# A change to a kernel

A Trainium2 kernel in raw Bass. Each change is traced through the code before it is run; then its result is given, and at the end why.

## The inputs

From the reference program:

~~~python
D_MODEL = 1024
BATCH = 1
SEQ = 512
DEPTH = 2
DEC_BATCH = 1
DEC_SEQ = 256
PAST_LEN = 128
GRID_W = 64
N_BRANCH = 3
BRANCH_WIDTH = D_MODEL // 2
ROPE_THETA = 10000.0
EPS = 1e-6
NEG = -1e30
A_QK_DIM = 64
A_V_DIM = 2 * A_QK_DIM
A_HEADS = BRANCH_WIDTH // A_V_DIM
A_QK_WIDTH = 2 * A_HEADS * A_QK_DIM
Q_BLOCK = 128
B_HEAD_DIM = 64
B_HEADS = BRANCH_WIDTH // B_HEAD_DIM
NA_KH = 8
NA_KW = 16
C_GROUPS = ((128, 1), (512, 4), (2048, 16))
C_HEAD_DIM = 128
C_HEADS_PER_GROUP = BRANCH_WIDTH // C_HEAD_DIM
C_HEADS = len(C_GROUPS) * C_HEADS_PER_GROUP
C_QKV_WIDTH = C_HEADS * C_HEAD_DIM
C_QBLOCK = 64
COL_A_Q = 0
COL_A_K = COL_A_Q + A_QK_WIDTH
COL_A_V = COL_A_K + A_QK_WIDTH
COL_B_Q = COL_A_V + BRANCH_WIDTH
COL_B_K = COL_B_Q + BRANCH_WIDTH
COL_B_V = COL_B_K + BRANCH_WIDTH
COL_C_Q = COL_B_V + BRANCH_WIDTH
COL_C_K = COL_C_Q + C_QKV_WIDTH
COL_C_V = COL_C_K + C_QKV_WIDTH
COL_Z = COL_C_V + C_QKV_WIDTH
COL_G = COL_Z + N_BRANCH * BRANCH_WIDTH
def setup_inputs(seed: int = 0) -> dict:
    key = jax.random.key(seed)
    ks = jax.random.split(key, 22)
    f32 = jnp.float32
    def nrm(k, shape, s):
        return jax.random.normal(k, shape, f32) * s
    def gain(k, shape):
        return 1.0 + 0.02 * jax.random.normal(k, shape, f32)
    return {
        'x_prompt': nrm(ks[0], (BATCH, SEQ, D_MODEL), 1.0),
        'x_sample': nrm(ks[1], (DEC_BATCH, DEC_SEQ, D_MODEL), 1.0),
        'c_prompt': nrm(ks[2], (BATCH, D_MODEL), 1.0),
        'c_sample': nrm(ks[3], (DEC_BATCH, D_MODEL), 1.0),
        'ln_g': gain(ks[4], (DEPTH, D_MODEL)),
        'w_ada': nrm(ks[5], (DEPTH, D_MODEL, 3 * D_MODEL), D_MODEL ** -0.5),
        'b_ada': nrm(ks[6], (DEPTH, 3 * D_MODEL), 0.02),
        'w_in': nrm(ks[7], (DEPTH, D_MODEL, IN_WIDTH), D_MODEL ** -0.5),
        'qn_a': gain(ks[8], (DEPTH, A_QK_DIM)),
        'kn_a': gain(ks[9], (DEPTH, A_QK_DIM)),
        'lam_q1': nrm(ks[10], (DEPTH, A_QK_DIM), 0.1),
        'lam_k1': nrm(ks[11], (DEPTH, A_QK_DIM), 0.1),
        'lam_q2': nrm(ks[12], (DEPTH, A_QK_DIM), 0.1),
        'lam_k2': nrm(ks[13], (DEPTH, A_QK_DIM), 0.1),
        'subln_a': gain(ks[14], (DEPTH, A_V_DIM)),
        'qn_b': gain(ks[15], (DEPTH, B_HEAD_DIM)),
        'kn_b': gain(ks[16], (DEPTH, B_HEAD_DIM)),
        'rpb_b': nrm(ks[17], (DEPTH, B_HEADS, 2 * NA_KH - 1, 2 * NA_KW - 1), 0.1),
        'qn_c': gain(ks[18], (DEPTH, C_HEAD_DIM)),
        'kn_c': gain(ks[19], (DEPTH, C_HEAD_DIM)),
        'w_br': nrm(ks[20], (DEPTH, N_BRANCH, BRANCH_WIDTH, D_MODEL), BRANCH_WIDTH ** -0.5),
        'w_out': nrm(ks[21], (DEPTH, D_MODEL, D_MODEL), D_MODEL ** -0.5),
    }
def setup_inputs(seed=0):
    import zlib
    import numpy as np
    out = dict(_drawn_inputs(seed))
    spreads = {}
    factors = {'ln_g': 6.128,
     'qn_a': 8.0,
     'kn_a': 8.0,
     'lam_q1': 8.0,
     'lam_k1': 8.0,
     'lam_q2': 16.746,
     'lam_k2': 4.44,
     'subln_a': 8.0,
     'qn_b': 8.0,
     'kn_b': 8.0,
     'rpb_b': 8.0,
     'qn_c': 8.0,
     'kn_c': 8.0}
    for name, (base, spread) in spreads.items():
        noise = np.random.default_rng([zlib.crc32(name.encode()), seed]).standard_normal(out[name].shape)
        drawn = base * np.exp(spread * noise) if base else spread * noise
        out[name] = __import__('jax').numpy.asarray(drawn.astype(out[name].dtype))
    for name, factor in factors.items():
        out[name] = (out[name] * factor).astype(out[name].dtype)
    return out
~~~

## The kernel

This version passes the check below. Parts that the changes do not touch are left out, as marked.

~~~python
from contextlib import ExitStack
import math
import numpy as np
import concourse.bass as bass
from concourse import mybir
F32 = mybir.dt.float32
F32R = mybir.dt.float32r
BF16 = mybir.dt.bfloat16
U16 = mybir.dt.uint16
ALU = mybir.AluOpType
ACT = mybir.ActivationFunctionType
AX = mybir.AxisListType
P = 128
D = 1024
DEPTH = 2
SEQ, DEC = 512, 256
TOK = SEQ + DEC
KC = D // P
BW = D // 2
HK = BW // P
TILES = TOK // P
GRID_W = 64
NA_KH, NA_KW = 8, 16
EPS = 1e-6
NEG = -1e30
LOWEST = -3.0e38
GROUPS = ((0, SEQ // P, SEQ), (SEQ // P, DEC // P, DEC))
COLS = ((0, SEQ), (SEQ, DEC))
SEGMENTS = ((0, 0, 256), (0, 256, 256), (1, SEQ, 256))
HEADS = 4
NG = dict(A=1, B=1, C=3)
SEGS = dict(A=4, B=4, C=2)
PIECE = 1536
RING = 4
ADA = 3 * P
ADA_GROUPS = (8, 3)
ROW_GAIN = dict(A=0, B=256, C=512)
ROW_LAM = 768
COL_LN, COL_ADA, COL_SUB, NCOLS = 0, 8, 56, 57
FIRST = 16
BY_POOL = (2, 5, 7)
BY_DVE = (0, 1, 3, 4, 6)
RPB_PAD = 64
RPB_HEAD = (2 * NA_KH - 1) * (2 * NA_KW - 1)
RPB_ALL = RPB_HEAD + 2 * RPB_PAD
RP = 7 * 31 + 32
RS = 3 * 31 + 64 + 2
def layer_units(l):
    out, ada = [], [("a", l, e) for e in range(ADA_GROUPS[l])]
    def head(kind, h, g=0, middle=False):
        for t in range(TILES):
            out.append(("q", l, kind, h, g, t))
            if t == 1 and middle and len(ada) > 3:
                out.append(ada.pop(0))
    def gates_and_merge(kind):
        out.extend(("z", l, kind, n) for n in range(8))
        for n in range(16):
            out.extend((("g", l, kind, n), ("b", l, kind, n)))
# ... lines 59 to 74 left out
LAYER_UNITS = [layer_units(l) for l in range(DEPTH)]
UNITS = [u for units in LAYER_UNITS for u in units]
AT = {u: n for n, u in enumerate(UNITS)}
# ... lines 78 to 93 left out
OPENED = [opened(u) for u in UNITS]
ATT = [a for a in OPENED if a is not None]
AT_TILE = {a: n for n, a in enumerate(OPENED)}
ATT_AT = {a: n for n, a in enumerate(ATT)}
assert len(ATT) == len(set(ATT)) == DEPTH * 3 * HEADS * TILES
def turned_events():
    out = []
    for n, u in enumerate(UNITS):
        if n >= 3 and OPENED[n - 3] is not None and OPENED[n - 3][1] == "A":
            out.append(("y", OPENED[n - 3]))
        if n >= 2 and UNITS[n - 2][0] in "qa":
            out.append(("t", UNITS[n - 2]))
    return out
TURNED = turned_events()
TURNED_BEFORE = {e: (TURNED[n - 1] if n else None) for n, e in enumerate(TURNED)}
def pieces_of(u):
    if u[0] == "q":
        return [("q", *u[1:5], half) for half in range(2)]
    if u[0] == "a":
        return [u]
    return [({"g": "m", "b": "m"}.get(u[0], u[0]), *u[1:-1], u[-1] // 2)]
FIRST_USE, LAST_USE = {}, {}
# ... lines 116 to 119 left out
PIECES = list(FIRST_USE)
SLOT_OF, BEFORE_IN_SLOT = {}, {}
# ... lines 122 to 125 left out
WIDTH = dict(q=PIECE, z=D, m=PIECE, o=D, a=2 * PIECE)
STORED = {p: n for n, p in enumerate(p for p in PIECES if p[0] != "a")}
def split_slots():
    out, before = {}, -1
    for n, p in enumerate(PIECES):
        if p[0] == "a" or n < 2:
            continue
        free = LAST_USE[BEFORE_IN_SLOT[p]] if BEFORE_IN_SLOT[p] else -1
        before = max(before + 1, min(free + 3, FIRST_USE[p] - 3))
        assert free < before < FIRST_USE[p] - 1, (p, free, before, FIRST_USE[p])
        out[before] = p
    return out
SPLIT_IN = split_slots()
SPLIT_ORDER = PIECES[:2] + [SPLIT_IN[n] for n in sorted(SPLIT_IN)]
class Tally:
    def __init__(self, sem, events, unit=1):
        self.sem, self.unit = sem, unit
        self.order = list(events)
        self.value = {e: unit * (n + 1) for n, e in enumerate(self.order)}
        self.told = 0
    def at(self, event):
        return self.sem, self.value[event]
    def inc(self, event):
        assert self.order[self.told] == event, (self.order[self.told], event)
        self.told += 1
        return self.sem, self.unit
def build(nc, x_in, c_in, w, w_mod, w_first, rows, cols, ada_first, rpb, ident_in, sum_in, rope_a, rope_c, mask_c, mask_s, mask_b, lam_c, y):
    ctx = ExitStack()
    with ctx:
        place = [16512]
        t_at = {}
        def sb(name, shape, dt=F32, offset=None):
            size = int(np.prod(shape[1:])) * (2 if dt == U16 else 4)
            at = place[0] if offset is None else offset
            t = nc.alloc_sbuf_tensor_at(name, shape, dt, offset=at)
            if offset is None:
                place[0] += -(-size // 32) * 32
            t_at[name] = at
            return t
# ... lines 165 to 188 left out
        rel_p = sb("rel_p", [P, 2, RP], F32, slot2)
        rel_s = sb("rel_s", [P, 2, RS], F32, slot2 + 4 * 2 * 256)
        bias = [sb(f"bias{b}", [P, 2, 256], F32, slot2 + 4 * (2 * (256 + 160) + 512 * b)) for b in range(4)]
        assert 2 * (256 + 160) + 2048 <= 3 * TOK + 9 * P
# ... lines 193 to 240 left out
        def pt(name, banks):
            return ctx.enter_context(nc.psum_tensor(name, [P, banks * 512], F32))
# ... lines 243 to 247 left out
        def sem(name):
            return ctx.enter_context(nc.semaphore(name))
        def tally(name, events, unit=1):
            return Tally(sem(name), events, unit)
        layers = range(DEPTH)
        items = [u for u in UNITS if u[0] == "q"]
# ... lines 254 to 258 left out
        halves = [(l, n) for l in range(DEPTH) for n in range(2 * KC)]
        consts_in = sem("consts_in")
        ones_set = sem("ones_set")
        silu_step = sem("silu_step")
        c_ready = sem("c_ready")
        x_loaded = sem("x_loaded")
        c_loaded = sem("c_loaded")
        first_in = [sem(f"first_in{i}") for i in range(4)]
        first_done = tally("first_done", range(4))
        first_copied = tally("first_copied", range(4))
        first_turned = sem("first_turned")
        first_summed = sem("first_summed")
        params_in = tally("params_in", layers, unit=32)
        rel_p_in = tally("rel_p_in", [(l, h) for l in layers for h in range(HEADS)], unit=16 * 8)
        rel_s_in = tally("rel_s_in", [(l, h) for l in layers for h in range(HEADS)], unit=16 * 4)
        y_kept = [tally(f"y_kept{b}", [(l, f) for l in layers for f in range(b, KC, 2)], unit=16) for b in range(2)]
        x_old_in = [tally(f"x_old_in{b}", [(l, f) for l in layers for f in range(b, KC, 2)], unit=16)
# ... lines 276 to 291 left out
        lam_ready = tally("lam_ready", layers)
        xn_ready = tally("xn_ready", [(l, seg, k) for l in layers for seg in range(3) for k in BY_DVE])
        pool_xn_ready = tally("pool_xn_ready", [(l, seg, k) for l in layers for seg in range(3) for k in BY_POOL])
        h_ready = tally("h_ready", [(l, seg, k) for l in layers for seg in range(3) for k in BY_POOL])
        pool_lo_ready = tally("pool_lo_ready", [(l, seg, k) for l in layers for seg in range(3) for k in BY_POOL])
        hi_ready = tally("hi_ready", [(l, seg, k) for l in layers for seg in range(3) for k in range(KC)])
        lo_ready = tally("lo_ready", [(l, seg, k) for l in layers for seg in range(3) for k in BY_DVE])
        out_hi_ready = tally("out_hi_ready", [(l, k) for l in layers for k in range(KC)])
        out_lo_ready = tally("out_lo_ready", [(l, k) for l in layers for k in range(KC)])
# ... lines 301 to 321 left out
        weight_ready = tally("weight_ready", ATT)
        bias_ready = tally("bias_ready", bias_parts)
        pt_ready = tally("pt_ready", ATT)
        pt_act = tally("pt_act", ATT)
# ... lines 326 to 336 left out
        def group_of(t):
            return 0 if t < GROUPS[0][1] else 1
        ROPE = dict(A=(cos_a, 32), C=(cos_c, 64))
        def bank_of(u):
            return (AT[u] % 2) * 512
        def tile_of(kind, h, g, part, t):
            if kind == "C" and g == 2:
                return own_v[:, t % 5, :] if part == 2 else own_qk[:, t % 2, part, :]
            b = 2 if kind == "C" and g == 1 else h % 2
            return qkv[b][:, part, t * P:(t + 1) * P]
        def keys_of(kind, t):
            return 256 if kind == "B" else GROUPS[group_of(t)][2]
        def near_blocks(t):
            return (t, t + 1) if t < 3 else (0, 3)
        def bias_part(t):
            return 0 if t < 3 else t - 2
        def blocks(kind, t):
            g0, n, keys = GROUPS[group_of(t)]
            if kind == "A":
                return [(b * P, 0, g0 + b, slice(0, P)) for b in range(n)]
            if kind == "B":
                tiles = near_blocks(t) if t < 4 else (4, 5)
                return [(m * 512 + b * P, 0, vt, slice(64 * m, 64 * m + 64))
                        for m in range(2) for b, vt in enumerate(tiles)]
            return ([(b * P, 0, g0 + b, slice(0, P)) for b in range(n)]
                    + [(keys + (g - 1) * P, g, t, slice(0, P)) for g in (1, 2)])
        def near(n):
            first = AT[LAYER_UNITS[UNITS[n][1]][0]]
            back = [n - i if n - i >= first else None for i in range(4)]
            return (*(None if i is None else OPENED[i] for i in back),
                    *(None if i is None else UNITS[i] for i in back[1:]))
        block = ctx.enter_context(nc.Block())
        @block.sync
        def _(sp):
            for i in range(4):
                sp.dma_start(first_ada[i][:], w_first[i]).then_inc(first_in[i], 16)
            for p in PIECES:
                b = SLOT_OF[p]
                if BEFORE_IN_SLOT[p]:
                    sp.wait_ge(*proj_ready.at(UNITS[LAST_USE[BEFORE_IN_SLOT[p]]]))
                if p[0] == "a":
                    sp.dma_start(w_ada[b][:], w_mod[sum(ADA_GROUPS[:p[1]]) + p[2]]).then_inc(*w_in[b].inc(p))
                else:
                    sp.dma_start(w_raw[b][:, 0:WIDTH[p[0]]], w[STORED[p], :, 0:WIDTH[p[0]]]).then_inc(*w_in[b].inc(p))
        @block.gpsimd
        def _(pool):
            pool.memset(ones[:], 1.0).then_inc(ones_set, 1)
            pool.memset(eps[:], EPS).then_inc(ones_set, 1)
            pool.memset(c_wide[:], 0.0).then_inc(ones_set, 1)
            def low_part(p):
                b, n = SLOT_OF[p], WIDTH[p[0]]
                pool.wait_ge(*w_hi_ready.at(p))
                pool.tensor_tensor(w_lo[b][:, 0:n], w_raw[b][:, 0:n], w_hi[b][:, 0:n].bitcast(F32),
                                   ALU.subtract).then_inc(*w_lo_ready.inc(p))
            def biases(l, h):
                for part, last in enumerate((2, 3, 4, 5)):
                    if part == 0:
                        pool.wait_ge(*rel_p_in.at((l, h)))
                    if part == 2:
                        pool.wait_ge(*rel_s_in.at((l, h)))
                    if h > 0:
                        pool.wait_ge(*masked.at((l, "B", h - 1, last)))
                    for m in range(2):
                        v = (rel_p if part < 2 else rel_s)[:, m, :]
                        mk = mb[:, 0, 32 * part:32 * part + 32] if part < 2 else mb[:, part - 1, :]
                        out = bias[part][:, m, :]
                        if part < 2:
                            for blk in range(2):
                                off = RP - 1 - (16 * blk if part == 0 else 8)
                                win = bass.AP(v.tensor, v.offset + off, [v.ap[0], [-1, 4], [-31, 8], [-4, 4]])
                                mp = bass.AP(mk.tensor, mk.offset + 16 * blk, [mk.ap[0], [4, 4], [0, 8], [1, 4]])
                                op = pool.tensor_tensor(
                                    out[:, blk * P:(blk + 1) * P].rearrange("p (r k c) -> p r k c", r=4, k=8), win, mp,
                                    ALU.add)
                        else:
                            off = RS - 1 - (2 - 2 * (part - 2))
                            win = bass.AP(v.tensor, v.offset + off, [v.ap[0], [-1, 4], [-31, 4], [-4, 16]])
                            mp = bass.AP(mk.tensor, mk.offset, [mk.ap[0], [16, 4], [0, 4], [1, 16]])
                            op = pool.tensor_tensor(out.rearrange("p (r k c) -> p r k c", r=4, k=4), win, mp, ALU.add)
                    op.then_inc(*bias_ready.inc((l, h, part)))
            def norm(l):
                for seg, (half, c0, n) in enumerate(SEGMENTS):
                    pool.wait_ge(*rn_ready.at((l, seg)))
                    for k in BY_POOL:
                        pool.tensor_tensor(normed[:, k, c0:c0 + n], merged[:, k, c0:c0 + n],
                                           rstd_all[:, c0:c0 + n], ALU.mult).then_inc(*pool_xn_ready.inc((l, seg, k)))
                    for k in BY_POOL:
                        pool.wait_ge(*hi_ready.at((l, seg, k)))
                        pool.tensor_tensor(act_lo[:, k, c0:c0 + n], normed[:, k, c0:c0 + n],
                                           act_hi[:, k, c0:c0 + n].bitcast(F32), ALU.subtract
                                           ).then_inc(*pool_lo_ready.inc((l, seg, k)))
            for p in PIECES[:2]:
                low_part(p)
            for n, u in enumerate(UNITS):
                if u == LAYER_UNITS[u[1]][0]:
                    norm(u[1])
                    pool.wait_ge(consts_in, 16 * 7)
                if u[0] == "q" and u[5] == 5 and (u[2] == "B" or u[2:4] == ("A", 3)) and u[2:4] != ("B", 3):
                    biases(u[1], (u[3] + 1) % HEADS)
        @block.tensor
        def _(pe):
            def project(u, out, sta, mov, chunks, between):
                for k in range(chunks):
                    for n, (s, m) in enumerate(((0, 0), (0, 1), (1, 0))):
                        op = pe.matmul(out, sta[s](k), mov[m](k), start=(k == 0 and n == 0),
                                       stop=(k == chunks - 1 and n == 2))
                    between(k)
                op.then_inc(*proj_ready.inc(u))
            def tokens(a, k, kind, t):
                if kind != "B" or t >= 4:
                    return a[:, k, t * P:(t + 1) * P]
                return a[:, k, t:SEQ:4]
            def claim(u):
                if AT[u] < 2:
                    return
                before = UNITS[AT[u] - 2]
                if before[0] in "qzbo":
                    pe.wait_ge(*dve_read.at(before))
                elif before[0] in "ag":
                    pe.wait_ge(*act_read.at(before))
            def columns_of(bank, c0, n, w_):
                for k in range(KC):
                    g = 32 * (k % 4)
                    op = pe.matmul(bank[g:g + 32, c0:c0 + n], c_wide[:, k, :], w_[:, k, :], start=k < 4, stop=k >= 4)
                return op
            def first_modulation():
                for i in range(4):
                    pe.wait_ge(first_in[i], 16)
                    op = columns_of(ps_score if i < 2 else ps_proj, (i % 2) * 512, 512, first_ada[i])
                    op.then_inc(*first_done.inc(i))
                mean_squares(0)
                pe.wait_ge(consts_in, 16 * 7)
                pe.wait_ge(*first_copied.at(3))
                for s in range(FIRST):
                    op = pe.matmul(ps_pv[:, 2 * s:2 * s + 2], first_row[:, s * P:(s + 1) * P], sums[:],
                                   start=True, stop=True)
                op.then_inc(first_turned, 1)
            def mean_squares(l):
                for half, (c0, n) in enumerate(COLS):
                    out = ps_pt[:, half * 512:half * 512 + n]
                    pe.wait_ge(*sq_added.at((l, 12 + half)))
                    pe.matmul(out, ones[:], sq_sum[:, c0:c0 + n], start=True, stop=False)
                    pe.wait_ge(*sq_all.at((l, 14 + half)))
                    pe.matmul(out, ones[:], sq_new[half][:, 0:n], start=False, stop=True
                              ).then_inc(*ms_ready.inc((l, half)))
            def scores(a):
# ... lines 483 to 495 left out
                else:
                    for m in range(2):
                        rows_ = slice(64 * m, 64 * m + 64)
                        q, k = qkv[h % 2][rows_, 0, t * P:(t + 1) * P], qkv[h % 2][rows_, 1, g0 * P:g0 * P + keys]
                        if kind == "B" and t < 4:
                            v = qkv[h % 2][rows_, 1, :]
                            b0, b1 = near_blocks(t)
                            k = bass.AP(v.tensor, v.offset + b0 * P, [v.ap[0], [(b1 - b0) * P, 2], [1, P]])
                        op = pe.matmul(ps_score[:, 512 * m:512 * m + keys], q, k, start=True, stop=True)
                op.then_inc(*score_ready.inc(a))
            def turn_probs(a):
                kind, t = a[1], a[3]
                pe.wait_ge(*weight_ready.at(a))
                if ATT_AT[a]:
                    before = ATT[ATT_AT[a] - 1]
                    pe.wait_ge(*pt_act.at(before))
                    if before in pt_dve.value:
                        pe.wait_ge(*pt_dve.at(before))
                for n, (c0, *_rest) in enumerate(blocks(kind, t)):
                    op = pe.transpose(ps_pt[:, n * P:(n + 1) * P], probs[ATT_AT[a] % 2][:, c0:c0 + P], ident[:])
                op.then_inc(*pt_ready.inc(a))
# ... lines 517 to 538 left out
            def turn_y(a):
                if TURNED_BEFORE[("y", a)]:
                    pe.wait_ge(*turned_out.at(TURNED_BEFORE[("y", a)]))
                pe.wait_ge(*y_ready.at(a))
                pe.transpose(ps_tr[:, 0:P], y_tok[:], ident[:]).then_inc(*turned_t.inc(("y", a)))
# ... lines 544 to 559 left out
            for n, u in enumerate(UNITS):
                l = u[1]
                a0, a1, a2, a3, u1, u2, u3 = near(n)
                def between(k):
                    if k == 1:
                        if a0 is not None:
                            scores(a0)
                        if a3 is not None and a3[1] == "A":
                            turn_y(a3)
# ... lines 569 to 578 left out
                if u[0] == "q":
# ... lines 580 to 582 left out
                    if (kind, h, g) == ("A", 0, 0) and t % 2 == 0:
                        pe.wait_ge(*lo_ready.at((l, t // 2, BY_DVE[-1])))
                        pe.wait_ge(*pool_lo_ready.at((l, t // 2, BY_POOL[-1])))
                    p0, p1 = (SLOT_OF[p] for p in pieces_of(u))
                    sta = [lambda k, a=a: tokens(a, k, kind, t) for a in (act_hi, act_lo)]
# ... lines 588 to 610 left out
                    def and_next(k):
                        between(k)
                        if u[0] == "o" and i == 0 and k < KC - 1:
                            pe.wait_ge(*out_lo_ready.at((l, k + 1)))
                    project(u, ps_proj[:, bank:bank + m], sta, mov, chunks, and_next)
                if u == LAYER_UNITS[l][-1] and l + 1 < DEPTH:
                    mean_squares(l + 1)
        @block.scalar
        def _(act):
            def load_params(l):
                act.dma_start(row[:], rows[l, 0:768].partition_broadcast(P)).then_inc(params_in.sem, 16)
                act.dma_start(col[:], cols[l]).then_inc(params_in.sem, 16)
            def load_lam(l):
                act.dma_start(row_lam[:], rows[l, 768:1024].partition_broadcast(P)).then_inc(*lam_in.inc(l))
            def high_part(p):
                b, n = SLOT_OF[p], WIDTH[p[0]]
                act.wait_ge(*w_in[b].at(p))
                act.activation(w_hi[b][:, 0:n], w_raw[b][:, 0:n], ACT.Copy).then_inc(*w_hi_ready.inc(p))
            def squares(l, n):
                half = n % 2
                c0, m = COLS[half]
                if n >= 4:
                    act.wait_ge(*sq_added.at((l, n - 2)))
                dst = sq_sum[:, c0:c0 + m] if n < 2 else sq_new[half][:, 0:m]
                act.activation(dst, merged[:, n // 2, c0:c0 + m], ACT.Square).then_inc(*sq_all.inc((l, n)))
            def lambda_exp(l):
                act.wait_ge(*lam_sums.at(l))
                act.activation(lam[:, 0:2], lam[:, 0:2], ACT.Exp).then_inc(*lam_exp.inc(l))
            rel_base = RPB_ALL - (RPB_PAD + 7 * 31 + 15)
            def load_prompt_biases(l, h):
                for m in range(2):
                    src = rpb[l, 2 * h + m]
                    for r in range(4):
                        act.dma_start(rel_p[32 * r:32 * r + 32, m, :],
                                      bass.AP(src.tensor, src.offset + (rel_base + 8 + r - RP),
                                              [[31, 8], [4, 4], [1, RP]])).then_inc(rel_p_in.sem, 16)
            def load_sample_biases(l, h):
                for m in range(2):
                    src = rpb[l, 2 * h + m]
                    for j in range(2):
                        act.dma_start(rel_s[64 * j:64 * j + 64, m, :],
                                      bass.AP(src.tensor, src.offset + (rel_base + 2 + j - RS),
                                              [[31, 4], [4, 16], [1, RS]])).then_inc(rel_s_in.sem, 16)
            def norm(l):
                for seg, (half, c0, n) in enumerate(SEGMENTS):
                    act.wait_ge(*ms_ready.at((l, half)))
                    act.activation(rstd_all[:, c0:c0 + n], ps_pt[:, c0:c0 + n], ACT.Ln,
                                   bias=eps[:], scale=1.0 / D).then_inc(*ln_all.inc((l, seg)))
                    act.wait_ge(*ln_all.at((l, seg)))
                    act.activation(rstd_all[:, c0:c0 + n], rstd_all[:, c0:c0 + n], ACT.Exp,
                                   scale=-0.5).then_inc(*rn_ready.inc((l, seg)))
                for seg, (half, c0, n) in enumerate(SEGMENTS):
                    for k in range(KC):
                        x = normed[:, k, c0:c0 + n]
                        if k in BY_POOL:
                            act.wait_ge(*pool_xn_ready.at((l, seg, k)))
                            act.activation(x, x, ACT.Identity, bias=mod[:, k, half:half + 1],
                                           scale=gain[:, k, half:half + 1]).then_inc(*h_ready.inc((l, seg, k)))
                            act.wait_ge(*h_ready.at((l, seg, k)))
                            act.activation(act_hi[:, k, c0:c0 + n], x, ACT.Copy).then_inc(*hi_ready.inc((l, seg, k)))
                        else:
                            act.wait_ge(*xn_ready.at((l, seg, k)))
                            act.activation(act_hi[:, k, c0:c0 + n], x, ACT.Identity,
                                           bias=mod[:, k, half:half + 1]).then_inc(*hi_ready.inc((l, seg, k)))
            def turn_out(u):
                act.wait_ge(*turned_t.at(("t", u)))
                if u[0] == "q":
                    _, _, kind, h, g, t = u
                    if kind == "C" and g == 2:
                        dst = own_qk[:, t % 2, :, :]
                    else:
                        dst = qkv[2 if kind == "C" and g == 1 else h % 2][:, 0:2, t * P:(t + 1) * P]
                    if kind == "B" and t < 4:
                        first, step = (((t - 1) * P + 2, P - 2) if t in (1, 2) else (3 * P, -3 * P) if t == 0
                                       else (2 * P + 2, P))
                        v = qkv[h % 2][:, 0, :]
                        act.activation(bass.AP(v.tensor, v.offset + first, [v.ap[0], [4, 32], [step, 2], [1, 2]]),
                                       ps_tr[:, 0:P].rearrange("p (x g m) -> p x g m", g=2, m=2), ACT.Copy)
                        act.activation(dst[:, 1, :], ps_tr[:, P:2 * P], ACT.Copy).then_inc(*turned_out.inc(("t", u)))
# ... lines 690 to 696 left out
            def turn_out_y(a):
                l, kind, h, t = a
                act.wait_ge(*turned_t.at(("y", a)))
                act.activation(y_t[:, h, t * P:(t + 1) * P], ps_tr[:, 0:P], ACT.Copy,
                               scale=sub_gain[:]).then_inc(*turned_out.inc(("y", a)))
            def take_y(a):
                l, kind, h, t = a
                src, dst = ps_pv[:, 0:P], y_t[:, h, t * P:(t + 1) * P]
                if kind == "B" and t < 4:
                    src = src.rearrange("p (x g m) -> p x g m", g=2, m=2)
                    first, step = (t + 8, -7) if t < 3 else (0, 11)
                    v = y_t[:, h, :]
                    dst = bass.AP(v.tensor, v.offset + first, [v.ap[0], [16, 32], [step, 2], [4, 2]])
                act.wait_ge(*pv_ready.at(a))
                act.activation(dst, src, ACT.Copy).then_inc(*y_out.inc(a))
            def take(u):
                bank = bank_of(u)
# ... lines 714 to 728 left out
            def rstds(u):
                kind = u[2]
                segs = SEGS[kind]
                d = 256 // segs
                act.wait_ge(*ssq_ready.at(u))
                act.activation(rstd_ln[:, 0:segs], ssq[:, 0:segs], ACT.Ln, bias=eps[:],
                               scale=1.0 / d).then_inc(*ln_ready.inc(u))
                act.wait_ge(*ln_ready.at(u))
                act.activation(rstd[:, 0:segs], rstd_ln[:, 0:segs], ACT.Exp,
                               scale=-0.5).then_inc(*rstd_ready.inc(u))
            def copy_probs(a):
                n = min(512, len(blocks(a[1], a[3])) * P)
                act.wait_ge(*pt_ready.at(a))
                if ATT_AT[a]:
                    act.wait_ge(*pv_ready.at(ATT[ATT_AT[a] - 1]))
                act.activation(probs_t[:, 0:n], ps_pt[:, 0:n], ACT.Copy).then_inc(*pt_act.inc(a))
            def exps(a):
                kind, t = a[1], a[3]
                n = ATT_AT[a]
                keys = keys_of(kind, t)
                pr = probs[n % 2]
                act.wait_ge(*ntop_ready.at(a))
                if kind == "C":
                    m = keys + 256
                    op = act.activation(pr[:, 0:m], pr[:, 0:m], ACT.Exp, bias=ntop[:, n % 4, 0:1],
                                        accum_out=den[:, n % 4, 0:1])
                else:
                    for m in range(2):
                        dst = pr[:, 512 * m:512 * m + keys]
                        src = ps_score[:, 512 * m:512 * m + keys] if kind == "A" else dst
                        op = act.activation(dst, src, ACT.Exp, bias=ntop[:, n % 4, m:m + 1],
                                            accum_out=den[:, n % 4, m:m + 1])
                op.then_inc(*exp_ready.inc(a))
            def y_rstds(a):
                n = ATT_AT[a]
                act.wait_ge(*pv_ready.at(a))
                act.wait_ge(*rden_ready.at(a))
                act.activation(square[:, 0:P], ps_pv[:, 0:P], ACT.Square, scale=rden[:, n % 4, 0:1],
                               accum_out=y_ss[:, 0:1]).then_inc(*y_sq.inc(a))
                act.wait_ge(*y_sq.at(a))
                act.activation(y_ss[:, 1:2], y_ss[:, 0:1], ACT.Ln, bias=eps[:],
                               scale=1.0 / P).then_inc(*y_ln.inc(a))
                act.wait_ge(*y_ln.at(a))
                act.activation(y_ss[:, 2:3], y_ss[:, 1:2], ACT.Exp, scale=-0.5).then_inc(*y_rstd.inc(a))
            def gated_high(u):
                i = u[3]
                c0, m = COLS[i % 2]
                act.wait_ge(*yz_ready.at(u))
                act.activation(yz_hi[:, i // 2, c0:c0 + m], prod[:, i % 2, 0:m], ACT.Copy
                               ).then_inc(*yz_hi_ready.inc(u))
            def load_old(l, f):
                if l > 0:
                    act.wait_ge(*y_kept[f % 2].at((l - 1, f)))
                act.dma_start(x_old[f % 2][:], (x_in if l == 0 else y)[:, f, :]).then_inc(*x_old_in[f % 2].inc((l, f)))
            def begin_output(l):
                act.wait_ge(*proj_ready.at(("b", l, "C", 15)))
                act.wait_ge(*part_ready.at(("b", l, "C", 15)))
                for k in range(KC):
                    act.activation(act_hi[:, k, :], merged[:, k, :], ACT.Copy).then_inc(*out_hi_ready.inc((l, k)))
                for f in range(2):
                    load_old(l, f)
                act.preload_act_table_set("natural_log_exp_and_others")
                if l + 1 < DEPTH:
                    lambda_exp(l + 1)
            def finish_output(u):
                _, l, i = u
                f = i // 2
                act.wait_ge(*dve_read.at(u))
                if l + 1 < DEPTH:
                    squares(l + 1, i)
                if i % 2 == 1:
                    act.dma_start(y[:, f, :], merged[:, f, :]).then_inc(*y_kept[f % 2].inc((l, f)))
                    if f + 2 < KC:
                        load_old(l, f + 2)
            for dst, src in ((c_t, c_in), (lamc, lam_c), (ada_b, ada_first)):
                act.dma_start(dst[:], src).then_inc(c_loaded, 16)
            for k in range(KC):
                act.dma_start(merged[:, k, :], x_in[:, k, :]).then_inc(x_loaded, 16)
            load_lam(0)
            load_params(0)
            for dst, src in ((ident, ident_in), (sums, sum_in), (cos_a, rope_a), (cos_c, rope_c), (mc_bits, mask_c),
                             (ms_bits, mask_s), (mb_bits, mask_b)):
                act.dma_start(dst[:], src).then_inc(consts_in, 16)
            act.preload_act_table_set("natural_log_exp_and_others")
            act.wait_ge(c_loaded, 16 * 3)
            act.activation(c_silu[:], c_t[:], ACT.Exp, scale=-1.0).then_inc(silu_step, 1)
            lambda_exp(0)
            act.wait_ge(x_loaded, 16 * KC)
            for n in range(2 * KC):
                squares(0, n)
            for p in PIECES[:2]:
                high_part(p)
            act.wait_ge(*lam_ready.at(0))
            for i in range(4):
                act.wait_ge(*first_done.at(i))
                act.activation(first_row[:, i * 512:(i + 1) * 512],
                               (ps_score if i < 2 else ps_proj)[:, (i % 2) * 512:(i % 2) * 512 + 512],
                               ACT.Copy).then_inc(*first_copied.inc(i))
            for n, u in enumerate(UNITS):
                l = u[1]
                a0, a1, a2, a3, u1, u2, u3 = near(n)
                if u == LAYER_UNITS[l][0]:
                    norm(l)
                if u == ("q", l, "A", 3, 0, 0):
                    load_prompt_biases(l, 0)
                    load_sample_biases(l, 0)
                if u[0] == "q" and u1 is not None and u1[0] == "b":
                    act.preload_act_table_set("natural_log_exp_and_others")
                if u1 is not None and u1[0] in "qa":
                    take(u1)
                if u1 is not None and u1[0] == "q":
                    rstds(u1)
                if a3 is not None and a3[1] == "A":
                    turn_out_y(a3)
                if a0 is not None:
                    exps(a0)
                    if a0[1] == "B" and a0[3] == 1 and a0[2] < 3:
                        act.wait_ge(*bias_ready.at((l, a0[2], 1)))
                        load_prompt_biases(l, a0[2] + 1)
                    if a0[1] == "B" and a0[3] == 3 and a0[2] < 3:
                        act.wait_ge(*bias_ready.at((l, a0[2], 3)))
                        load_sample_biases(l, a0[2] + 1)
                if a2 is not None:
                    (y_rstds if a2[1] == "A" else take_y)(a2)
                if a1 is not None:
                    copy_probs(a1)
                if u2 is not None and u2[0] in "qa":
                    turn_out(u2)
                if u1 is not None and u1[0] in "zg":
                    take(u1)
                if u1 is not None and u1[0] == "z":
                    gated_high(u1)
                if u == ("z", l, "C", 2) and l + 1 < DEPTH:
                    act.wait_ge(*qk_ready.at(("q", l, "C", 3, 2, 5)))
                    act.wait_ge(*mod_summed.at(("a", l, ADA_GROUPS[l] - 1)))
                    load_params(l + 1)
                if u1 is not None and u1[0] == "b" and u[0] == "o":
                    if l + 1 < DEPTH:
                        act.wait_ge(*dve_read.at(u1))
                        load_lam(l + 1)
                    begin_output(l)
                if n in SPLIT_IN:
                    high_part(SPLIT_IN[n])
                if u1 is not None and u1[0] == "o":
                    finish_output(u1)
                if u == LAYER_UNITS[l][-1]:
                    finish_output(u)
            for b in range(2):
                act.wait_ge(*y_kept[b].at((DEPTH - 1, KC - 2 + b)))
        @block.vector
        def _(dve):
            def settle():
                dve.memset(fence[:], 0.0)
# ... lines 882 to 890 left out
                def after(op):
                    op.then_inc(*mod_step.inc((l, step[0])))
                    step[0] += 1
# ... lines 894 to 910 left out
            def scale_gain(l):
# ... lines 912 to 919 left out
                lng = col[:, COL_LN:COL_LN + 8]
                lng = bass.AP(lng.tensor, lng.offset, [lng.ap[0], [1, 8], [0, 2]])
                dve.scalar_tensor_tensor(out=gain[:], in0=mod[:, 8:16, :], scalar=1.0, in1=lng, op0=ALU.add,
                                         op1=ALU.mult).then_inc(*mod_ready.inc(l))
            def add_squares(l, n):
                c0, m = COLS[n % 2]
                dve.wait_ge(*sq_all.at((l, n)))
                if n >= 4:
                    dve.wait_ge(*sq_added.at((l, n - 2)))
                dve.tensor_tensor(sq_sum[:, c0:c0 + m], sq_sum[:, c0:c0 + m], sq_new[n % 2][:, 0:m], ALU.add
                                  ).then_inc(*sq_added.inc((l, n)))
            def norm(l):
                def low(seg, k):
                    half, c0, n = SEGMENTS[seg]
                    dve.wait_ge(*hi_ready.at((l, seg, k)))
                    dve.scalar_tensor_tensor(out=act_lo[:, k, c0:c0 + n], in0=normed[:, k, c0:c0 + n],
                                             scalar=mod[:, k, half:half + 1],
                                             in1=act_hi[:, k, c0:c0 + n].bitcast(F32), op0=ALU.add,
                                             op1=ALU.subtract).then_inc(*lo_ready.inc((l, seg, k)))
                dve.wait_ge(*mod_ready.at(l))
                for seg, (half, c0, n) in enumerate(SEGMENTS):
                    dve.wait_ge(*rn_ready.at((l, seg)))
                    for j, k in enumerate(BY_DVE):
                        dve.scalar_tensor_tensor(out=normed[:, k, c0:c0 + n], in0=merged[:, k, c0:c0 + n],
                                                 scalar=gain[:, k, half:half + 1], in1=rstd_all[:, c0:c0 + n],
                                                 op0=ALU.mult, op1=ALU.mult).then_inc(*xn_ready.inc((l, seg, k)))
                        if j >= 2:
                            low(seg, BY_DVE[j - 2])
                    low(seg, BY_DVE[-2])
                    low(seg, BY_DVE[-1])
            def item_begin(u):
                _, _, kind, h, g, t = u
# ... lines 952 to 961 left out
                if kind in ROPE:
                    table, hd = ROPE[kind]
                    cos, sin = (bass.AP(v.tensor, v.offset, [v.ap[0], [0, segs], [0, 2], [1, hd]])
                                for v in (table[:, 0, t, :], table[:, 1, t, :]))
                    v = gained[:]
                    swapped = bass.AP(v.tensor, v.offset + hd, [v.ap[0], [2 * hd, segs], [-hd, 2], [1, hd]])
                    dve.wait_ge(*dve_read.at(u))
                    dve.tensor_tensor(turned[:].rearrange("p (s h d) -> p s h d", h=2, d=hd),
# ... lines 970 to 973 left out
            def item_end(u):
# ... lines 975 to 993 left out
                dve.scalar_tensor_tensor(out=y3, in0=y2, scalar=-3.0 * d, in1=y0, op0=ALU.add,
                                         op1=ALU.mult).then_inc(*newton_step.inc((u, 2)))
                src = turned if kind in ROPE else gained
                r = bass.AP(y3.tensor, y3.offset, [y3.ap[0], [1, segs], [0, d]])
                if u != items[0]:
                    dve.wait_ge(*turned_t.at(("t", items[items.index(u) - 1])))
# ... lines 1000 to 1002 left out
                dve.tensor_tensor(qk[:].rearrange("p (s d) -> p s d", s=segs),
                                  src[:].rearrange("p (s d) -> p s d", s=segs), r, ALU.mult
                                  ).then_inc(*qk_ready.inc(u))
            def tops(a):
# ... lines 1007 to 1019 left out
                elif kind == "B":
                    dve.wait_ge(*bias_ready.at((l, h, bias_part(t))))
                    settle()
                    for m in range(2):
# ... lines 1024 to 1044 left out
                dst = ntop[:, n % 4, 0:1] if kind == "C" else ntop[:, n % 4, :]
                dve.tensor_scalar(dst, src, -1.0, None, ALU.mult).then_inc(*ntop_ready.inc(a))
            def divisors(a):
                l, kind, h, t = a
# ... lines 1049 to 1068 left out
            def copy_probs(a):
                n = len(blocks(a[1], a[3])) * P
                dve.wait_ge(*pt_ready.at(a))
                if ATT_AT[a]:
                    dve.wait_ge(*pv_ready.at(ATT[ATT_AT[a] - 1]))
                dve.tensor_copy(probs_t[:, 512:n], ps_pt[:, 512:n]).then_inc(*pt_dve.inc(a))
            def scale_y(a):
                n = ATT_AT[a]
                if n and ATT[n - 1][1] == "A":
                    dve.wait_ge(*turned_t.at(("y", ATT[n - 1])))
                dve.wait_ge(*y_rstd.at(a))
                dve.tensor_scalar(y_tok[:], ps_pv[:, 0:P], rden[:, n % 4, 0:1], y_ss[:, 2:3],
                                  ALU.mult, ALU.mult).then_inc(*y_ready.inc(a))
            def modulate(u):
                _, l, e = u
                s0 = 3 * e if l == 0 else FIRST + 3 * e
                n = 2 * min(3, 24 - s0)
                dve.wait_ge(*turned_out.at(("t", u)))
                dve.tensor_tensor(mod[:].rearrange("p f g -> p (f g)")[:, 2 * s0:2 * s0 + n], mod_new[:, e % 2, 0:n],
                                  col[:, COL_ADA + 2 * s0:COL_ADA + 2 * s0 + n], ALU.add).then_inc(*mod_summed.inc(u))
# ... lines 1089 to 1105 left out
            def gated_low(u):
                i = u[3]
                c0, m = COLS[i % 2]
                dve.wait_ge(*yz_hi_ready.at(u))
                dve.tensor_tensor(yz_lo[:, i // 2, c0:c0 + m], prod[:, i % 2, 0:m],
                                  yz_hi[:, i // 2, c0:c0 + m].bitcast(F32), ALU.subtract).then_inc(*yz_lo_ready.inc(u))
# ... lines 1112 to 1131 left out
            def begin_output(l):
                for k in range(KC):
                    dve.wait_ge(*out_hi_ready.at((l, k)))
                    dve.tensor_tensor(act_lo[:, k, :], merged[:, k, :], act_hi[:, k, :].bitcast(F32),
                                      ALU.subtract).then_inc(*out_lo_ready.inc((l, k)))
                dve.wait_ge(*out_lo_ready.at((l, KC - 1)))
                if l + 1 < DEPTH:
                    prepare(l + 1)
                    scale_gain(l + 1)
# ... lines 1141 to 1155 left out
            def low_part(p):
                b, n = SLOT_OF[p], WIDTH[p[0]]
                dve.wait_ge(*w_hi_ready.at(p))
                dve.tensor_tensor(w_lo[b][:, 0:n], w_raw[b][:, 0:n], w_hi[b][:, 0:n].bitcast(F32),
                                  ALU.subtract).then_inc(*w_lo_ready.inc(p))
# ... lines 1161 to 1197 left out
def _quarter():
    i = np.arange(P)
    return 16 * (i // 16) + 4 * (i % 4) + i // 4 % 4
def _order():
    a = np.arange(P)
    prompt = [4 * _quarter() + r for r in range(4)]
    sample = [4 * (a % 64) + 2 * u + a // 64 for u in range(2)]
    return prompt, sample
def _rope(dim):
    inv = np.float32(10000.0) ** (-np.arange(0, dim, 2, dtype=np.float32) / np.float32(dim))
    prompt, sample = _order()
    pos = np.stack(prompt + sample, axis=1).astype(np.float32)
    ang = (pos[:, :, None] * inv[None, None, :]).astype(np.float32)
    return np.stack([np.cos(ang), np.sin(ang)], axis=1).astype(np.float32)
# ... lines 1212 to 1214 left out
    def m(ok):
        return np.where(ok, 0, neg).astype(np.uint16)
# ... lines 1217 to 1235 left out
def _strip(m, c0, n=P):
    k = m.shape[0] // P
    return m[:, c0:c0 + n].reshape(k, P, n).transpose(1, 0, 2)
def _ada_groups(w_ada):
    w = np.zeros((sum(ADA_GROUPS), P, KC, ADA), np.float32)
    for l in range(DEPTH):
        for s in range(0 if l + 1 < DEPTH else FIRST, 24):
            n = s if l + 1 < DEPTH else s - FIRST
            w[sum(ADA_GROUPS[:l]) + n // 3, :, :, n % 3 * P:(n % 3 + 1) * P] = _strip(
                w_ada[l + 1 if s < FIRST else l], s * P)
    first = np.stack([_strip(w_ada[0], 512 * i, 512) for i in range(4)])
    return w, first
def _cols(ln_g, b_ada, subln_a):
    cols = np.zeros((DEPTH + 1, P, NCOLS), np.float32)
    b = b_ada.reshape(DEPTH, 24, P).transpose(0, 2, 1)
    for l in range(DEPTH):
        cols[l, :, COL_LN:COL_LN + 8] = ln_g[l].reshape(8, P).T
        if l + 1 < DEPTH:
            cols[l, :, COL_ADA:COL_ADA + 2 * FIRST] = np.repeat(b[l + 1, :, :FIRST], 2, axis=1)
        cols[l, :, COL_ADA + 2 * FIRST:COL_ADA + 48] = np.repeat(b[l, :, FIRST:], 2, axis=1)
        cols[l, :, COL_SUB] = subln_a[l]
    return cols, np.repeat(b[0, :, :FIRST], 2, axis=1)
# ... lines 1258 to 1261 left out
    for p, at in STORED.items():
# ... lines 1263 to 1278 left out
def kernel(x_prompt, x_sample, c_prompt, c_sample, ln_g, w_ada, b_ada, w_in, qn_a, kn_a, lam_q1, lam_k1, lam_q2,
# ... lines 1280 to 1294 left out
    rpb = np.pad(npy(rpb_b).reshape(DEPTH, 8, RPB_HEAD), ((0, 0), (0, 0), (RPB_PAD, RPB_PAD)))[:, :, ::-1]
# ... lines 1296 to 1298 left out
    data = dict(x_in=x_in, c_in=c_in, w=w, w_mod=w_mod, w_first=w_first, rows=rows, cols=cols,
                ada_first=ada_first, rpb=rpb, ident_in=np.eye(P, dtype=np.float32),
                sum_in=np.tile(np.eye(32, 2, dtype=np.float32), (4, 1)),
# ... lines 1302 to 1304 left out
    for name, a in data.items():
        a = np.ascontiguousarray(a)
        arrays["in_" + name] = a
        args[name] = nc.dram_tensor("in_" + name, a.shape, mybir.dt.from_np(a.dtype), kind="ExternalInput").ap()
    y = nc.dram_tensor("out_y", (P, KC, TOK), F32, kind="ExternalOutput").ap()
# ... lines 1310 to 1320 left out
~~~

## The check

Each version is built for the chip and then run in the instruction-level simulator with its race detector on. The run must end, and the outputs must be finite and agree with the reference within bounds. A version can fail by a data race, a semaphore race, a deadlock, NaN or inf, wrong values, a read of memory that it has not written, or a refusal by the build. The simulator fills memory that was never written with NaN and refuses most reads of bytes that still belong to an earlier tile.

## Change 1, to the kernel above

~~~diff
--- before.py
+++ after.py
@@ -368,6 +368,25 @@
         block = ctx.enter_context(nc.Block())
         @block.sync
         def _(sp):
+            rel_base = RPB_ALL - (RPB_PAD + 7 * 31 + 15)
+            def load_biases(l, h):
+                if h == 0:
+                    sp.wait_ge(*xn_ready.at((l, 2, BY_DVE[-1])))
+                    sp.wait_ge(*pool_xn_ready.at((l, 2, BY_POOL[-1])))
+                else:
+                    sp.wait_ge(*bias_ready.at((l, h - 1, 3)))
+                for m in range(2):
+                    src = rpb[l, 2 * h + m]
+                    for r in range(4):
+                        sp.dma_start(rel_p[32 * r:32 * r + 32, m, :],
+                                     bass.AP(src.tensor, src.offset + (rel_base + 8 + r - RP),
+                                             [[31, 8], [4, 4], [1, RP]])).then_inc(rel_p_in.sem, 16)
+                for m in range(2):
+                    src = rpb[l, 2 * h + m]
+                    for j in range(2):
+                        sp.dma_start(rel_s[64 * j:64 * j + 64, m, :],
+                                     bass.AP(src.tensor, src.offset + (rel_base + 2 + j - RS),
+                                             [[31, 4], [4, 16], [1, RS]])).then_inc(rel_s_in.sem, 16)
             for i in range(4):
                 sp.dma_start(first_ada[i][:], w_first[i]).then_inc(first_in[i], 16)
             for p in PIECES:
@@ -378,6 +397,11 @@
                     sp.dma_start(w_ada[b][:], w_mod[sum(ADA_GROUPS[:p[1]]) + p[2]]).then_inc(*w_in[b].inc(p))
                 else:
                     sp.dma_start(w_raw[b][:, 0:WIDTH[p[0]]], w[STORED[p], :, 0:WIDTH[p[0]]]).then_inc(*w_in[b].inc(p))
+                if p[0] == "q" and p[5] == 0:
+                    if p[2:4] == ("A", 3):
+                        load_biases(p[1], 0)
+                    if p[2] == "B" and p[3] > 0:
+                        load_biases(p[1], p[3])
         @block.gpsimd
         def _(pool):
             pool.memset(ones[:], 1.0).then_inc(ones_set, 1)
@@ -636,21 +660,6 @@
             def lambda_exp(l):
                 act.wait_ge(*lam_sums.at(l))
                 act.activation(lam[:, 0:2], lam[:, 0:2], ACT.Exp).then_inc(*lam_exp.inc(l))
-            rel_base = RPB_ALL - (RPB_PAD + 7 * 31 + 15)
-            def load_prompt_biases(l, h):
-                for m in range(2):
-                    src = rpb[l, 2 * h + m]
-                    for r in range(4):
-                        act.dma_start(rel_p[32 * r:32 * r + 32, m, :],
-                                      bass.AP(src.tensor, src.offset + (rel_base + 8 + r - RP),
-                                              [[31, 8], [4, 4], [1, RP]])).then_inc(rel_p_in.sem, 16)
-            def load_sample_biases(l, h):
-                for m in range(2):
-                    src = rpb[l, 2 * h + m]
-                    for j in range(2):
-                        act.dma_start(rel_s[64 * j:64 * j + 64, m, :],
-                                      bass.AP(src.tensor, src.offset + (rel_base + 2 + j - RS),
-                                              [[31, 4], [4, 16], [1, RS]])).then_inc(rel_s_in.sem, 16)
             def norm(l):
                 for seg, (half, c0, n) in enumerate(SEGMENTS):
                     act.wait_ge(*ms_ready.at((l, half)))
@@ -829,9 +838,6 @@
                 a0, a1, a2, a3, u1, u2, u3 = near(n)
                 if u == LAYER_UNITS[l][0]:
                     norm(l)
-                if u == ("q", l, "A", 3, 0, 0):
-                    load_prompt_biases(l, 0)
-                    load_sample_biases(l, 0)
                 if u[0] == "q" and u1 is not None and u1[0] == "b":
                     act.preload_act_table_set("natural_log_exp_and_others")
                 if u1 is not None and u1[0] in "qa":
@@ -842,12 +848,6 @@
                     turn_out_y(a3)
                 if a0 is not None:
                     exps(a0)
-                    if a0[1] == "B" and a0[3] == 1 and a0[2] < 3:
-                        act.wait_ge(*bias_ready.at((l, a0[2], 1)))
-                        load_prompt_biases(l, a0[2] + 1)
-                    if a0[1] == "B" and a0[3] == 3 and a0[2] < 3:
-                        act.wait_ge(*bias_ready.at((l, a0[2], 3)))
-                        load_sample_biases(l, a0[2] + 1)
                 if a2 is not None:
                     (y_rstds if a2[1] == "A" else take_y)(a2)
                 if a1 is not None:
~~~

### Trace

1. The diff, in order.
   - Hunk 1 (sync): adds `rel_base` and `load_biases(l, h)`. It waits `xn_ready` and `pool_xn_ready` for h == 0, or `bias_ready.at((l, h - 1, 3))` for h > 0. It then issues 8 DMAs into `rel_p` and 4 into `rel_s`, on `rel_p_in.sem` and `rel_s_in.sem`.
   - Hunk 2 (sync): calls it inside the `PIECES` loop after the half 0 piece of ("A", 3), and after the half 0 piece of B heads 1, 2, 3.
   - Hunk 3 (scalar): removes both load helpers.
   - Hunk 4 (scalar): removes the calls at `("q", l, "A", 3, 0, 0)`.
   - Hunk 5 (scalar): removes the calls after `exps(a0)` with their waits on `bias_ready` parts 1 and 3.

2. Operands and counts. A q piece is `("q", *u[1:5], half)`, so p[1] is l, p[2] kind, p[3] h, p[4] g, p[5] half. The test `p[5] == 0` picks half 0 and fires once per head. Prompt loads are 2 × 4 = 8 DMAs, 128 in all, matching `unit=16 * 8`; sample loads are 2 × 2 = 4, 64 in all, matching `unit=16 * 4`. The destination slices are the removed ones: 32 partitions of RP = 249 words, 64 partitions of RS = 159 words. A plain DMA with equal dtypes is legal from SP. The counts agree.

3. Could two loads share a semaphore in flight? Head h loads after `bias_ready (l, h-1, 3)`. Pool signals that after waiting `rel_p_in` and `rel_s_in` for h-1 at their full values. Hence no wait value can be filled by a later load's increments. The same wait orders Pool's reads of both buffers before the overwrite: each Pool read depends on or precedes the signalled instruction, though consecutive Pool instructions are not a barrier between Q7 cores. Each part's last op carries its own signal; the part 3 signal is the one waited. Parts 0 and 1 read `rel_p` without being waited directly; each core takes its instructions in order, so all cores finishing part 3 have finished the earlier ones. That closes the overwrite.

4. Head 0 in layer 1: does the write to `slot2` meet old readers? `xn_ready` on segment 2 follows `rn_ready`, which follows `ms_ready`, which PE signals in `mean_squares(l + 1)` after the last unit of layer 0. PE matmuls complete in program order, so layer 0's attention reads are behind it. Pool's and DVE's own norm signals cover their earlier work. The exact allocation of `slot2` is left out. SP has also waited, for ring reuse, on a projection in this layer's A heads, so the norm is well behind. No overlap follows from the printed lines.

5. Does the head 0 wait stop SP from feeding something the norm needs? Of SP's weights, the norm of layer l needs those of layer l-1's projections, those of the first modulation and, through ACT's queue, its own layer's first two pieces. The wait sits after piece (A, 3, half 0), whose predecessors in the list include all of those weights. It can be met.

6. Now the h > 0 wait, and what SP holds back while it stands there. SP has issued `("q", l, "B", h, 0, 0)`; `("q", l, "B", h, 0, 1)` comes next and cannot be issued before `bias_ready (l, h-1, 3)`. The question is whether that signal needs the held piece.
   - h = 1: needs `bias_ready (l, 0, 3)`. In `biases(l, 0)`, `if h > 0` is false, so only the two loads are needed, issued at piece (A, 3). This is satisfied.
   - h = 2: needs `bias_ready (l, 1, 3)`. `biases(l, 1)` at part 3 does `pool.wait_ge(*masked.at((l, "B", 0, 5)))`. So DVE must have masked the scores of attention (B, 0, 5).

7. When can (B, 0, 5) be scored? `scores(a0)` runs at k == 1 of the unit that opens it, one attention per unit, since `OPENED` holds one entry per unit. `opened` is left out. The printed lower bound: the projection of tile t is turned at unit n+2 (`turn_out(u2)`, late in ACT's unit), so keys of sample tile 5 of B head 0 exist only after the second unit past (B, 0, 5). The buffers `qkv[h % 2]` hold a head while the next is projected. A head's A attention over tiles 0 to 3 needs key tile 3, turned in the same head's unit 5, so tile 0 opens no earlier than the next head's tile 0, and tile 5 no earlier than its tile 5. A B head handled by the same pipeline opens (B, 0, 5) at unit (B, 1, 5).

8. When do ACT and DVE demand the held piece? `high_part(SPLIT_IN[n])` waits `w_in` of the piece at unit `before`. With F = unit (q, B, 2, 0): `before = max(before + 1, min(free + 3, FIRST_USE[p] - 3))`, asserted `before < FIRST_USE[p] - 1`, thus at most F-2, which is unit (B, 1, 4) when no ada unit stands between. For a ring of four, the predecessor of (B, 2, half 1) is likely last used in head B 1, and `FIRST_USE[p] - 3`, unit (B, 1, 3), decides. Half 0 takes (B, 1, 2) or so and half 1 the next, about (B, 1, 3). The slot map is partly left out, but the assertion's bound holds anyway.

9. Follow the block. ACT reaches `high_part` of (B, 2, half 1) by unit (B, 1, 4) at the latest and waits on `w_in`, which SP has not issued. ACT therefore does no `take`, `rstds` or `exps` for later units. DVE's `low_part` waits `w_hi_ready` for that piece, so DVE also stops near there. `masked (l, "B", 0, 5)` must come from DVE at unit (B, 1, 5), after PE's scores there. Pool holds at part 3. SP holds on Pool. The cycle is SP → Pool → DVE → ACT → SP.

10. Could slack break it? PE may run ahead by a unit, but masking is DVE's, and DVE and ACT both follow their unit loops. Only opening (B, 0, 5) at about (B, 1, 3) or earlier would escape; the buffers and the one-attention-per-unit rate argue against that. In the earlier code the loads and their waits stood on ACT at a0 = (B, h, 1) and (B, h, 3), asking for head h's own already needed parts, and SP never waited for a bias. The new wait is the one that gates weights.

11. Remaining removals. The dropped waits on `bias_ready` parts 1 and 3 protected only the moved loads, since ACT does not read `bias`. ACT keeps every other order it printed.

12. Weighing. Counts, operands and overwrites close. The fault is the weight piece (B, 2, half 1) queued behind a bias wait that needs attention (B, 0, 5), which comes after the split of that same piece. It does not depend on timing. The residual doubt is `opened`, which is left out. The forecast is a hang in layer 0 at B head 2.

Verdict before the run: it deadlocks (chance of passing: 12 in 100).

### Result

The version deadlocked.

~~~text
DeadlockException: Deadlock detected!
simulate(): machine quiescent with 32 timeline(s) still parked — deadlock:
  core 0 I-17464: parked on SemWait { wait: SyncWait { sync_type: semaphore, id: 121, ant_name: Some("w_in0"), wait_mode: sem_ge_imm, wait_value: Some(160), wait_reg: None }, receive_overhead_ns: 8 }
  core 0 I-22626: parked on SemWait { wait: SyncWait { sync_type: semaphore, id: 151, ant_name: Some("sq_ready"), wait_mode: sem_ge_imm, wait_value: Some(34), wait_reg: None }, receive_overhead_ns: 7 }
  core 0 I-229: parked on SemWait { wait: SyncWait { sync_type: semaphore, id: 170, ant_name: Some("bias_ready"), wait_mode: sem_ge_imm, wait_value: Some(8), wait_reg: None }, receive_overhead_ns: 0 }
[cut]
~~~

## Trying a fix

Steps 6 to 9 found it. `bias_ready` 8 is likely `(0, 1, 3)`, which SP awaits before loading head 2; `w_in0` 160 is likely the withheld half 1 piece, and `sq_ready` 34 item (B, 1, 3). Both halves must be issued before the bias wait.

~~~diff
--- before.py
+++ after.py
@@ -398,5 +398,5 @@
                 else:
                     sp.dma_start(w_raw[b][:, 0:WIDTH[p[0]]], w[STORED[p], :, 0:WIDTH[p[0]]]).then_inc(*w_in[b].inc(p))
-                if p[0] == "q" and p[5] == 0:
+                if p[0] == "q" and p[5] == 1:
                     if p[2:4] == ("A", 3):
                         load_biases(p[1], 0)
~~~

For head 2 the wait now holds only pieces after (B, 2, half 1). Around a ring of four, their slots are freed by head B 1's last units, where attention (B, 0, 5) is masked, and their splits come later still. Head 3 repeats this one head on. DMA counts and waits are unchanged. The risk is the left-out slot map and `opened`, or an interleaved ada piece needed sooner; both look unlikely. Chance of passing: 86 in 100.

The patched version passed the check.

The run confirms that issuing half 1 before the bias wait removes the deadlock; the patched version was not run on a chip. The patch cures the fault and keeps the loads on SP. It also moves the loads of heads 0 and 1, whose waits were not shown to be at fault, behind one more weight piece; testing half 1 for heads 2 and 3 alone would be narrower. The slot of the withheld piece and the slot reuse in the forecast were guesses at left-out lines.

## Why change 1 failed

A queue that feeds weights may wait only for signals that need none of the pieces behind the wait. The rule comes from the in-order queue of SP and from `high_part`, which waits for a piece at least two units before its first use. Before the change SP waited only on `proj_ready`, for slot reuse, and the bias waits stood on ACT. A chip would hang too, since the waits form a cycle in the code's own queues.

The trace in hindsight. The forecast was right, and steps 8 and 9 decided it. Step 10 is false where it says the old waits asked for "head h's own already needed parts": at tile 1 `bias_part` gives 0 while part 1 was waited, and at tile 3 it gives 1 while part 3 was waited. Those parts serve tiles 3 and 5. Step 9's "Pool holds at part 3" is unconfirmed, since Pool may stand at an earlier part. Step 7 rested on the left-out `opened`, step 8 on a partly left-out slot map. The patched version passes with half 1 issued first, which bears out that order; the slot of the piece stays open.

To carry over. When loads with a wait move onto a queue that also feeds weights, list what is issued behind the wait and find the earliest unit at which another engine demands it, including early splits. Then check that the waited signal does not need work that stands behind that demand, on that engine or on one that waits for it.
